# A change to a kernel

A Trainium2 kernel in raw Bass. Each change is traced through the code before it is run; then its result is given, and at the end why.

## The inputs

From the reference program:

~~~python
D_MODEL = 1024
BATCH = 1
SEQ = 512
DEPTH = 2
CHUNK = 64
N_MIXERS = 2
N_A = (DEPTH + 1) // 2
N_B = DEPTH // 2
D_RNN = D_MODEL
RG_BLOCKS = 4
RG_BW = D_RNN // RG_BLOCKS
CONV_W = 4
RG_C = 8.0
SB_HEADS = 16
SB_HEAD_DIM = D_MODEL // SB_HEADS
Q_BLOCK = 128
D_FF = int(math.ceil(8 * D_MODEL / 3 / 256) * 256)
RMS_EPS = 1e-6
DEPTH_2 = 1
GRID_W = 64
HEAD_DIM = 64
NA_HEADS = 8
NA_KH_MAX = 8
NA_KW = 16
NA_QBLK = 16
NA_BAND = 2 * NA_KW
NA_W = NA_HEADS * HEAD_DIM
GQA_HEADS = 8
GQA_KV_HEADS = 2
GQA_QBLK = 128
ROPE_THETA = 10000.0
GQA_Q_W = GQA_HEADS * HEAD_DIM
GQA_KV_W = GQA_KV_HEADS * HEAD_DIM
MEM_TOKENS = 256
MEM_HEADS = 4
MEM_HEAD_DIM = 128
MEM_W = MEM_HEADS * MEM_HEAD_DIM
N_BRANCH = 3
BRANCH_WIDTH = 512
GATE_W = N_BRANCH * D_MODEL
IN_W = 3 * NA_W + GQA_Q_W + 2 * GQA_KV_W + MEM_W + GATE_W
N_EXPERTS = 16
EC_CAPACITY_FACTOR = 2
D_FF_EXPERT = 1024
LN_EPS = 1e-5
DN_ALPHA = (2 * DEPTH_2) ** 0.25
DN_BETA = (8 * DEPTH_2) ** -0.25
NEG_INF = -1e30
def setup_inputs(seed=0):
    out = dict(first_inputs(seed))
    for name, value in second_inputs(seed + 1).items():
        if name != "x":
            out[name + "_2"] = value
    return out
def setup_inputs(seed=0):
    import zlib
    import numpy as np
    out = dict(_drawn_inputs(seed))
    spreads = {}
    factors = {'norm_mix_g': 2.92,
     'a_b_r': 8.0,
     'a_b_i': 8.0,
     'b_gate_2': 8.0,
     'na_rpb_2': 29.273,
     'gqa_q_gain_2': 8.0,
     'gqa_k_gain_2': 8.0,
     'ln2_b_2': 2.75}
    for name, (base, spread) in spreads.items():
        noise = np.random.default_rng([zlib.crc32(name.encode()), seed]).standard_normal(out[name].shape)
        drawn = base * np.exp(spread * noise) if base else spread * noise
        out[name] = __import__('jax').numpy.asarray(drawn.astype(out[name].dtype))
    for name, factor in factors.items():
        out[name] = (out[name] * factor).astype(out[name].dtype)
    return out
~~~

## The kernel

This version passes the check below. Parts that the changes do not touch are left out, as marked.

~~~python
import math
from collections import namedtuple
from contextlib import ExitStack
import numpy as np
import concourse.bass as bass
from concourse import mybir
F = mybir.dt.float32
R = mybir.dt.float32r
B16 = mybir.dt.bfloat16
ALU = mybir.AluOpType
ACT = mybir.ActivationFunctionType
AX = mybir.AxisListType
T = 512
D = 1024
DC = 8
FF = 2816
FH = 11
# ... lines 18 to 20 left out
NRAW = 6
# ... lines 22 to 27 stand in the diff
NRING = 16
# ... lines 29 to 40 left out
NVEC = _at
# ... lines 42 to 48 left out
NORMS = (("gmix", 0), ("gffn", 0), ("gmix", 8), ("gffn", 8), ("gfin", 0))
# ... lines 50 to 52 left out
class Signal:
    def __init__(self, sem, known, step=1):
        self.sem, self.known, self.step, self.n, self.at = sem, known, step, 0, {}
    def did(self, *event):
        self.n += self.step
        self.at[event] = self.n
        return self.sem, self.step
    def also(self, *event):
        self.at[event] = self.n
    def __call__(self, *event):
        return self.sem, self.known[event] if self.known is not None else 1
Group = namedtuple("Group", "units total n rhs fresh k0")
Part = namedtuple("Part", "u first tiles ends")
class Order:
    def __init__(self):
# ... lines 68 to 74 stand in the diff
        b = self.free.pop(0)
        self.bank[key], self.before[key] = b, self.freed.get(b)
    def release(self, key, signal, *event):
        b = self.bank[key]
        assert b not in self.free
        self.freed[b] = (signal, event)
        self.free.append(b)
    def only(self, *which):
        self.free = list(which)
    def unit(self, name, idx, tiles):
        self.units.append((name, idx, tiles))
        return len(self.units) - 1
    def group(self, key, units, rhs, fresh=False, n=T, k0=0):
        parts = [u if isinstance(u, Part) else Part(self.unit(*u), 0, u[2], True) for u in units]
        self.groups[key] = Group(parts, sum(p.tiles for p in parts), n, rhs, fresh, k0)
        self.claim(*key)
    def tiles(self, key, k0, k1):
        g, k = self.groups[key], 0
# ... lines 93 to 100 stand in the diff
        self.group(key, units, rhs, fresh, n, k0)
        self.tiles(key, 0, self.groups[key].total)
    def lin_steps(self, key, units, rhs, done, fresh=False, n=T, size=4):
        self.group(key, units, rhs, fresh, n)
        total = self.groups[key].total
        for k in range(0, total, size):
            self.tiles(key, k, min(k + size, total))
            if k + size >= total:
                done()
# ... lines 110 to 115 stand in the diff
            next(gen, None)
def finish(gen):
    for _ in gen:
        pass
def rglru_order(o):
    def x(c):
        o.lin(("x", c), [("win", (8 + c,), 8)], "h")
    def x_scaled(c):
        o.add("x_scaled", c)
        o.release(("x", c), "scaled", "x", c)
# ... lines 126 to 132 stand in the diff
        o.add("gates", n, u)
# ... lines 134 to 148 left out
    def out(c, last):
# ... lines 150 to 157 stand in the diff
    halves = [("win", (8, slice(None), slice(4 * i, 4 * i + 4)), 4) for i in range(2)]
    o.group(("x", 0), halves, "h", True)
# ... lines 160 to 272 left out
    o.release(("rs", n), "root", "rs", n)
# ... lines 274 to 301 stand in the diff
            for i in range(3):
# ... lines 303 to 356 left out
        o.freed[b] = ("soft", ("t", DC - 1, b // 3))
    o.only(0, 1, 2, 3, 4, 5, 6, 7)
# ... lines 359 to 377 stand in the diff
            halves()
            o.tiles(key, 1, 8)
        else:
            key = ("out", 1, c, "last")
            o.lin(key, [Part(u, c % 4 // 2, 1, c % 4 == 2)], "o", fresh=c == 0, k0=DC - 1)
# ... lines 383 to 390 stand in the diff
    o.claim("mask2")
# ... lines 392 to 403 left out
        o.bank[key], o.before[key] = b, obank[b]
# ... lines 405 to 410 left out
    def gate(g, d, size=4):
# ... lines 412 to 416 left out
    def branch(g, d, size=4):
# ... lines 418 to 423 left out
    def branches(g, size=4):
# ... lines 425 to 438 left out
        units = [(g, u) for g in groups for u in range(g["n"])]
# ... lines 440 to 460 left out
    def rope(name, tile, size=4):
# ... lines 462 to 489 left out
    for h in range(4):
# ... lines 491 to 496 left out
        o.release(("mk", h), "scaled", "mk", h)
    for t in range(2):
# ... lines 499 to 505 stand in the diff
# ... lines 506 to 636 left out
        o.freed[b] = obank[b]
# ... lines 638 to 646 left out
# ... lines 647 to 653 stand in the diff
def experts_order(o, us):
# ... lines 655 to 781 left out
        for half in range(2):
# ... lines 783 to 855 left out
    for half in range(2):
        for c in range(0, DC, 2):
            o.add("out", half, c)
def whole_order():
# ... lines 860 to 864 left out
# ... lines 865 to 870 stand in the diff
    S = {}
    with ExitStack() as ctx:
        def sb(name, shape, dt=F, cx=None):
            return (cx or ctx).enter_context(nc.sbuf_tensor(name, shape, dt))
        def signal(name, step=1):
            S[name] = Signal(ctx.enter_context(nc.semaphore("s_" + name)), plan[name] if plan is not None else None, step)
            return S[name]
        PS = ctx.enter_context(nc.psum_tensor("PS", [128, 8, 512], F))
        X = sb("X", [128, DC, T])
# ... lines 880 to 885 left out
        SM = sb("SM", [128, 16])
# ... lines 887 to 889 left out
        RS = sb("RS", [128, T], F, dense)
# ... lines 891 to 893 left out
        HH = sb("HH", [128, DC, T], R, dense)
        HL = sb("HL", [128, DC, T], R, dense)
        RAW = [sb(f"RAW{i}", [128, 1024], F, dense) for i in range(NLATE)]
# ... lines 897 to 900 left out
        WH = [sb(f"WH{i}", [128, 1024], R, dense) for i in range(NSPL)]
        WL = [sb(f"WL{i}", [128, 1024], R, dense) for i in range(NSPL)]
        GX = sb("GX", [128, 2, T], F, dense)
        ph = ExitStack()
# ... lines 905 to 917 left out
        WM = sb("WM", [128, T], R, pa)
        pa.close()
# ... lines 920 to 925 stand in the diff
            ML[l] = sb(f"ML{l}", [128, FH, T], R, ph)
# ... lines 927 to 932 stand in the diff
        OL = sb("OL", [128, DC, T], R, ph)
        QK = [sb(f"QK{i}", [128, 3, T], F, ph) for i in range(2)]
# ... lines 935 to 939 left out
        ph = ExitStack()
        YP = [sb(f"YP{i}", [128, 2, 4, T], R, ph) for i in range(2)]
        ACC = sb("ACC", [128, DC, T], F, ph)
# ... lines 943 to 957 left out
        PG = [sb(f"PG{i}", [128, T], F, pg) for i in range(4)]
# ... lines 959 to 961 left out
        NV, BI = [None] * 2, [None] * 2
# ... lines 963 to 973 left out
        GH = sb("GH", [128, DC, T], R, ph)
        GL = sb("GL", [128, DC, T], R, ph)
# ... lines 976 to 996 left out
        PE = sb("PE", [128, 4, 256], R, px)
        HG = [sb("HG", [128, 512], F, px)[:, :], C[:, CST["ones"] + 2048:CST["ones"] + 2560]]
        HT = [t.rearrange("p (c n) -> p c n", n=128) for t in HG]
        late = [sb(f"SL{i}", [128, 2048], F, px) for i in (15, 10, 11)]
# ... lines 1001 to 1010 left out
        SL = early + late + once + x_slots
# ... lines 1012 to 1014 left out
        SD = sb("SD", [128, 3, 4], F, px)
# ... lines 1016 to 1020 left out
        d_raw = [signal(f"d_raw{i}", 16) for i in range(NRAW)]
# ... lines 1022 to 1025 left out
        lin, red, att, tr, ex = (signal(n) for n in ("lin", "red", "att", "tr", "ex"))
        whs, hi, sq, root, gate, soft, prob, turn, silu, yout, xnat, lnx = (signal(n) for n in (
            "whs", "hi", "sq", "root", "gate", "soft", "prob", "turn", "silu", "yout", "xnat", "lnx"))
        wlo, summed, lo, rsv, scaled, conv, xup, turned, stick, smax, masked, gated, roped, route, xs, mul, ln = (
# ... lines 1030 to 1035 stand in the diff
            return C[:, CST[n] + a:CST[n] + a + w]
# ... lines 1037 to 1044 left out
        RQ = {f"q{c}": AF[:, 8 * (c % 2):8 * (c % 2) + 8] for c in range(4)}
        ROPE = {"k": (KS[:, 0, :], KS[:, 1, :])}
        for c in range(4):
            ROPE[f"q{c}"] = YP[1][:, 0, c, :], YP[1][:, 1, c, :]
# ... lines 1049 to 1056 stand in the diff
            return PS[:, o.bank[key], :]
# ... lines 1058 to 1065 left out
        def freed(*key):
            name, event = o.before[key]
            return S[name](*event)
# ... lines 1069 to 1083 left out
        where.update((i, j) for j, i in enumerate(ring))
        issue = ring[:NEARLY] + [SPARE[0][0]] + ring[NEARLY:NEARLY + 2] + [SPARE[1][0], SPARE[2][0]] + ring[NEARLY + 2:]
        turns = [where[i] for i in range(len(SL))]
        for i in range(len(SL), len(loads)):
            while i > spare.get(turns[0], i):
                turns.pop(0)
            where[i] = turns.pop(0)
            turns.append(where[i])
# ... lines 1092 to 1104 stand in the diff
                    src = src.rearrange("c p n -> p c n")
                elif by_k or name == "wout" and isinstance(idx[0], slice):
                    src = src.rearrange("c p a n -> p c a n")
# ... lines 1108 to 1114 stand in the diff
                    e.wait_ge(*lin(*o.last(("br", 0, DC - 1))))
                elif n == 7:
                    e.wait_ge(*lo("g", DC - 1))
# ... lines 1118 to 1142 left out
                else:
                    dst = SL[j][:, :].rearrange("p (e f n) -> p e f n", e=2, f=2)
# ... lines 1145 to 1152 left out
        def pool_program(e):
# ... lines 1154 to 1156 left out
                e.memset(XB[i][:, 0:4], 0.0).then_inc(*pool.did("pad", i))
# ... lines 1158 to 1163 stand in the diff
                    e.tensor_tensor(RI[p][:, 1, :], RI[p][:, 1, :], XC[2 * (n % 2) + p][:, :], ALU.mult).then_inc(
# ... lines 1165 to 1203 left out
                elif kind == "x_turn":
                    tb, = a
                    e.wait_ge(*tr("xt", tb, 1))
                    e.wait_ge(*hi("xh", tb))
                    e.tensor_tensor(XL[:, tb, :], XF[:, tb, :], XH[:, tb, :].bitcast(F), ALU.subtract).then_inc(
                        *xnl.did(tb))
                elif kind == "branch" and a[0] == 1:
# ... lines 1211 to 1220 stand in the diff
                e.wait_ge(*sa(n, c - 1))
                e.tensor_tensor(SA[:, :], SA[:, :], SQ[:, c % 2, :], ALU.add).then_inc(*sa.did(n, c))
        def x_ready(e, n, c):
            if n == 0:
                e.wait_ge(*d_x[c]())
            else:
# ... lines 1227 to 1237 stand in the diff
            e.wait_ge(*smax("m", *key))
            e.activation(P, Sc, ACT.Exp, bias=SM[:, 4 * k + 1:4 * k + 2], scale=scale,
                         accum_out=SM[:, 4 * k + 2:4 * k + 3]).then_inc(*prob.did(*key))
        def act_turn(e, key, dst, n):
            e.wait_ge(*tr(*key))
            e.activation(dst, bank(*key)[:, 0:128 * n].rearrange("p (j q) -> p j q", j=n), ACT.Copy).then_inc(
                *turn.did(*key))
        def act_program(e):
            for c in range(DC):
                e.dma_start(X[:, c, :], I["x"][:, c, :]).then_inc(*d_x[c].did())
            for kind, *a in o.steps:
# ... lines 1249 to 1252 left out
                elif kind == "high":
                    n, c = a
                    name, i = NORMS[n]
# ... lines 1256 to 1266 stand in the diff
                    for c in range(DC):
                        e.activation(S0[:, c, :], X[:, c, :], ACT.Square).then_inc(*sq.did(0, c))
                    e.activation(SM[:, 0:1], vec("eps", 0), ACT.Sqrt).then_inc(*gate.did("lam", 3))
# ... lines 1270 to 1323 left out
                elif kind == "gelu":
                    n, = a
                    for p in range(2):
                        e.wait_ge(*scaled("gt", 2 * n + p))
                        e.activation(GG[p][:, :], GG[p][:, :], ACT.Gelu_apprx_tanh).then_inc(*gate.did("gelu", n, p))
                elif kind == "scan_out":
                    n, *ps = a
                    for p in ps or range(2):
                        e.wait_ge(*conv("y", n, p))
# ... lines 1333 to 1340 stand in the diff
                elif kind == "scores":
                    c, _ = a
# ... lines 1343 to 1539 left out
                elif kind == "out" and a[1] % 4 == 0:
                    half, c = a
                    e.wait_ge(*tr("ot", half, c))
                    for y in range(2):
                        e.activation(X[:, c + y, 256 * half:256 * half + 256], bank("ot", half, c)[:, 256 * y:256 * y + 256],
                                     ACT.Identity, bias=vec("l2b", c + y), scale=vec("l2g", c + y)).then_inc(
                            *lnx.did("out", half, c + y))
                    if half and c == 4:
                        for z in (0, 4):
                            e.wait_ge(*lnx("out", 1, z + 1))
                            e.dma_start(OUT[z:z + 2, :, 256:512].rearrange("c p n -> p c n"), X[:, z:z + 2, 256:512]).then_inc(
# ... lines 1551 to 1559 stand in the diff
        def dve_scaled(e, dst, src, done, event, m=1.0, r=None):
            r = RS[:, 0:T] if r is None else r
            e.wait_ge(*lin(*done))
            if m == 1.0:
                e.tensor_tensor(dst, src, r, ALU.mult).then_inc(*scaled.did(*event))
            else:
                e.scalar_tensor_tensor(out=dst, in0=src, scalar=m, in1=r, op0=ALU.mult, op1=ALU.mult).then_inc(
                    *scaled.did(*event))
# ... lines 1568 to 1580 left out
        def dve_program(e):
            for kind, *a in o.steps:
# ... lines 1583 to 1586 left out
# ... lines 1587 to 1596 stand in the diff
# ... lines 1597 to 1665 left out
                elif kind == "add_x":
# ... lines 1667 to 1669 left out
                    e.wait_ge(*lin(*o.last(key)))
                    if m == 1.0:
                        e.tensor_tensor(X[:, c, :], X[:, c, :], bank(*key), ALU.add).then_inc(*xup.did(*key))
                    else:
                        e.scalar_tensor_tensor(out=X[:, c, :], in0=bank(*key), scalar=m, in1=X[:, c, :], op0=ALU.mult,
# ... lines 1675 to 1687 stand in the diff
# ... lines 1688 to 1955 left out
                    e.tensor_reduce(m4, lg, AX.X, ALU.add).then_inc(*route.did("sum"))
# ... lines 1957 to 1994 left out
                    e.tensor_tensor(PQ[:, :], bank("pos")[:, 0:128], CH[:, :].bitcast(F), ALU.mult).then_inc(
                        *route.did("pq"))
# ... lines 1997 to 2058 left out
                elif kind == "out" and a[1] % 4:
                    half, c = a
                    e.wait_ge(*tr("ot", half, c))
                    for y in range(2):
                        e.tensor_scalar(X[:, c + y, 256 * half:256 * half + 256], bank("ot", half, c)[:, 256 * y:256 * y + 256],
                                        vec("l2g", c + y), vec("l2b", c + y), ALU.mult, ALU.add).then_inc(
                            *ln.did("out", half, c + y))
        def pe_tiles(e, key, k0, k1):
# ... lines 2067 to 2073 stand in the diff
                            e.wait_ge(*wlo("u", u))
                        if k == 0 and o.before[key]:
                            e.wait_ge(*freed(*key))
                        xh, xl = pe_operand(e, g, key, g.k0 + k)
# ... lines 2078 to 2081 left out
                        if t == nt - 1 and ends:
                            m.then_inc(*lin.did("u", u))
                            if k == g.total - 1:
                                lin.also("g", *key)
# ... lines 2086 to 2091 stand in the diff
                    e.wait_ge(*lo("h", {"x": 0, "g": 1 + 2 * key[1], "qkv": 2, "qm": 4}[key[0]], k))
                return HH[:, k, :], HL[:, k, :]
            if g.rhs == "y":
                if g.fresh:
                    e.wait_ge(*lo("y", k))
# ... lines 2097 to 2122 left out
        def pe_program(e):
# ... lines 2124 to 2129 stand in the diff
                        m = e.matmul(bank("warm0"), WM[:, 0:128], WM[:, :], start=True, stop=True)
# ... lines 2131 to 2141 left out
                        *red.did("rs", n))
# ... lines 2143 to 2149 stand in the diff
                            if o.before["ri", n, p, w]:
# ... lines 2151 to 2219 left out
                elif kind == "natural":
# ... lines 2221 to 2225 left out
                    else:
                        _, c, j = key
                        e.wait_ge(*scaled("nv", c))
                        pe_turn(e, key, [NB[:, cb, 128 * hf:128 * hf + 128] for cb in (2 * j, 2 * j + 1) for hf in range(2)])
                elif kind == "mv":
# ... lines 2231 to 2237 stand in the diff
                            mh, ml = (M[:, k, 128 * t:128 * t + 128] for M in (MMH, MML))
# ... lines 2239 to 2345 left out
                elif kind == "residual":
                    for tb in range(4):
                        for h in range(2):
                            if o.before["mix", tb, h]:
                                e.wait_ge(*freed("mix", tb, h))
                            for c in range(4):
                                if tb == 0:
                                    e.wait_ge(*xup("final", 4 * h + c))
                                e.matmul(bank("mix", tb, h)[:, 128 * c:128 * c + 128], rows(tb, h)[:, c, :], ident,
# ... lines 2355 to 2361 stand in the diff
                    for tb in tbs:
                        xh, xl = (G[:, k, 128 * tb:128 * tb + 128] for G in (GH, GL))
# ... lines 2364 to 2614 left out
    half = 32
# ... lines 2616 to 2623 left out
        st = np.clip(col - 8, 0, 48)
# ... lines 2625 to 2635 left out
    vec = np.zeros((128, NVEC), np.float32)
# ... lines 2637 to 2676 left out
        "wg": np.stack([_tiles(w) for w in f["ffn_w_gate"]]),
        "wu": np.stack([_tiles(w) for w in f["ffn_w_up"]]),
        "wd": np.stack([np.stack([_tiles(w[:1408]), _tiles(w[1408:])]) for w in wd]),
        "wqkv": _tiles(f["b_w_qkv"][0]),
        "wbo": _tiles(f["b_w_out"][0]),
# ... lines 2682 to 2705 left out
~~~

## The check

Each version is built for the chip and then run in the instruction-level simulator with its race detector on. The run must end, and the outputs must be finite and agree with the reference within bounds. A version can fail by a data race, a semaphore race, a deadlock, NaN or inf, wrong values, a read of memory that it has not written, or a refusal by the build. The simulator fills memory that was never written with NaN and refuses most reads of bytes that still belong to an earlier tile.

## Change 1, to the kernel above

~~~diff
--- before.py
+++ after.py
@@ -22,6 +22,8 @@
 NLATE = 4
 NSPL = 3
 AHEAD = 2
+HALVES = 2 * NSPL
+W11, T1, T3, W22, W21, T2, T4 = range(7)
 NE = 16
 CAP = 64
 NEARLY = 10
@@ -68,7 +70,7 @@
         self.steps, self.units, self.groups = [], [], {}
         self.bank, self.before = {}, {}
         self.free, self.freed = list(range(8)), {}
-        self.rounded, self.parted = set(), set()
+        self.rounded, self.parted, self.first_unit = set(), set(), {}
     def add(self, *step):
         self.steps.append(step)
     def claim(self, *key):
@@ -93,8 +95,8 @@
         for p in g.units:
             a, b = max(k, k0), min(k + p.tiles, k1)
             if a < b:
-                if a == k and p.first == 0 and p.u + AHEAD not in self.parted:
-                    self.add("split_low" if p.u + AHEAD in self.rounded else "split", p.u + AHEAD)
+                if a == k and p.first == 0:
+                    self.add("ahead", p.u)
                 self.add("mm", key, a, b)
             k += p.tiles
     def lin(self, key, units, rhs, fresh=False, n=T, k0=0):
@@ -110,6 +112,39 @@
             yield
     def last(self, key):
         return "g", *key
+    def size(self, u):
+        return 1 if self.units[u][0] == "st" else 2
+    def settle(self):
+        self.pos, p = [], 0
+        for u in range(len(self.units)):
+            p += p % self.size(u)
+            self.pos.append(p)
+            p += self.size(u)
+        steps, self.steps, v = self.steps, [], AHEAD
+        for s in steps:
+            if s[0] != "ahead":
+                self.steps.append(s)
+                continue
+            while v < len(self.units) and self.pos[v] + self.size(v) <= self.pos[s[1]] + HALVES:
+                self.split(v)
+                v += 1
+    def split(self, u):
+        name, idx, _ = self.units[u]
+        if name != "st":
+            if u not in self.parted:
+                self.add("split_low" if u in self.rounded else "split", u)
+            return
+        l, i, j = idx
+        if i % FH == 0 and j == W11:
+            self.add("sum", l, i, T1)
+            self.add("sum", l, i, T3)
+        self.add("split", u)
+        if j == T1:
+            self.add("sum", l, i, T2)
+        elif j == W21:
+            self.add("sum", l, i, T4)
+        elif j in (T2, T4) and (i + 1) % FH:
+            self.add("sum", l, i + 1, T1 if j == T2 else T3)
 def step(gen, n=1):
     for _ in range(n):
         if gen is not None:
@@ -126,7 +161,7 @@
     def gates(n):
         u = len(o.units)
         o.units.append(("wri", (n,), 8))
-        o.add("split", u + AHEAD)
+        o.add("ahead", u)
         for p in range(2):
             for w in range(2):
                 o.claim("ri", n, p, w)
@@ -150,8 +185,7 @@
         key = ("out", 0, c, "last") if last else ("out", 0, c)
         add_x(o, key, c)
         if last or c > 3:
-            o.add("high", 1, c)
-            o.add("low", 1, c)
+            normal(o, 1, c)
     o.claim("warm0")
     o.add("warm0")
     o.release(("warm0",), "red", "warm0")
@@ -274,28 +308,64 @@
 def add_x(o, key, c, mul=1.0):
     o.add("add_x", key, c, mul)
     o.release(key, "xup", *key)
+def normal(o, n, c):
+    o.add("high", n, c)
+    if n in (1, 3):
+        o.add("differ" if c < 4 else "combine", n, c % 4)
+    o.add("low", n, c)
+    if n in (1, 3) and c > 3:
+        o.add("combine_low", n, c % 4)
 def ffn_order(o, layer, norm):
+    def outputs(i):
+        o.add("outputs", layer, i)
+        for b in "cba":
+            o.release((b, layer, i), "scaled", b, layer, i)
     for half in range(2):
         for f in range(FH):
             i = half * FH + f
-            o.lin(("g", layer, i), [("wg", (layer, i), 8)], "h", fresh=i == 0)
-            o.group(("u", layer, i), [("wu", (layer, i), 8)], "h")
-            k = 6 if layer else 4
-            o.tiles(("u", layer, i), 0, k)
+            u = [o.unit("st", (layer, i, j), 4) for j in range(7)][0]
+            o.first_unit[layer, i] = u
+            pair = next(([n, n + 1] for m in (3, 4, 8) for n in o.free[:m] if n + 1 in o.free[:m]))
+            three = pair + [n for n in o.free if n not in pair][:1]
+            for b, n in zip("abc", three):
+                o.free.remove(n)
+                o.bank[b, layer, i], o.before[b, layer, i] = n, o.freed.get(n)
+            def product(j, k0=0, k1=4):
+                if k0 == 0:
+                    o.add("ahead", u + j)
+                o.add("product", layer, i, j, k0, k1)
+            product(W11)
             if i == 0:
+                product(T1, 0, 3)
+                o.add("first", layer, i)
+                product(T3, 0, 3)
+                product(W21, 0, 3)
+                for j in (T1, T3, W21):
+                    product(j, 3, 4)
+                product(W22)
+                product(T2)
                 rest(o, norm - 1)
-            o.tiles(("u", layer, i), k, 8)
-            o.add("swiglu", layer, half, f)
-            o.release(("g", layer, i), "scaled", "g", layer, i)
-            o.release(("u", layer, i), "scaled", "u", layer, i)
+            else:
+                if f:
+                    outputs(i - 1)
+                product(T1)
+                o.add("first", layer, i)
+                product(T3)
+                if f:
+                    o.add("swiglu", layer, half, f - 1)
+                product(W22)
+                product(W21)
+                product(T2)
+            product(T4)
+        outputs(i)
+        o.add("swiglu", layer, half, f)
         for c in range(DC):
             key = ("d", layer, half, c)
             o.lin(key, [("wd", (layer, half, c, slice(None), slice(0, 6)), 6),
                         ("wd", (layer, half, c, slice(None), slice(6, 11)), 5)], ("m", layer, half), fresh=c == 0)
             add_x(o, key, c)
             if half == 1:
-                o.add("high", norm, c)
-                o.add("low", norm, c)
+                normal(o, norm, c)
 def sb_order(o):
     def project():
         for c in range(DC):
@@ -359,19 +429,13 @@
     added = []
     def halves():
         while added:
-            c = added.pop(0)
-            o.add("high", 3, c)
-            o.add("low", 3, c)
+            normal(o, 3, added.pop(0))
     for c in range(DC):
         key = ("out", 1, c)
         if c % 4 == 0:
             u = o.unit("wbo", (slice(c, c + 3, 2), slice(None), DC - 1), 2)
         if c == DC - 1:
-            o.group(key, [("wbo", (c,), 8)], "o")
-            u = len(o.units) - 1 + AHEAD
-            o.parted.add(u)
-            o.add("split_high", u)
-            o.tiles(key, 0, 8)
+            o.lin(key, [("wbo", (c,), 8)], "o")
         elif c % 2:
             o.group(key, [("wbo", (c,), 8)], "o")
             o.tiles(key, 0, 1)
@@ -383,8 +447,6 @@
         add_x(o, key, c)
         added.append(c)
     halves()
-    o.add("split_low", u)
-    o.awaited = u
 def mixer2_order(o):
     o.late = len(o.units)
     o.claim("mask")
@@ -499,7 +561,7 @@
         o.claim("mv", t)
     for j in range(4):
         u = o.unit("wmkv", (slice(4, 8), slice(None), slice(2 * j, 2 * j + 2)), 8)
-        o.add("split", u + AHEAD)
+        o.add("ahead", u)
         o.add("mv", j, u)
         if j > 1:
             step(kg, 1)
@@ -647,7 +709,7 @@
     us = []
     for k in range(DC):
         us.append(o.unit("w2o", (slice(None), slice(None), k), 8))
-        o.add("split", us[k] + AHEAD)
+        o.add("ahead", us[k])
         if k < 5:
             o.add("mix", k, us[k], range(4), (0, 1))
     return us
@@ -865,6 +927,7 @@
     us = mixer2_order(o)
     o.n_dense = len(o.units)
     experts_order(o, us)
+    o.settle()
     return o
 def program(nc, I, OUT, plan, stop=None):
     o = whole_order()
@@ -920,6 +983,7 @@
         TA = [sb(f"TA{i}", [128, 3, T], F, ph) for i in range(2)]
         ph.close()
         MH, ML, G1, S1, U1 = [None] * 2, [None] * 2, [None] * 2, [None] * 2, [None] * 2
+        SH, SO = [None] * 2, [None] * 2
         for l in range(2):
             ph = ExitStack()
             MH[l] = sb(f"MH{l}", [128, FH, T], R, ph)
@@ -927,6 +991,8 @@
             G1[l] = sb(f"G1{l}", [128, 2, T], F, ph)
             S1[l] = sb(f"S1{l}", [128, 2, T], F, ph)
             U1[l] = sb(f"U1{l}", [128, 2, T], F, ph)
+            SH[l] = sb(f"SH{l}", [128, 4, 3, 256], R, ph)
+            SO[l] = sb(f"SO{l}", [128, 4, 3, 256], R, ph)
             ph.close()
         ph = ExitStack()
         OH = sb("OH", [128, DC, T], R, ph)
@@ -1030,6 +1096,7 @@
             signal(n) for n in ("wlo", "summed", "lo", "rsv", "scaled", "conv", "xup", "turned", "stick", "smax",
                                 "masked", "gated", "roped", "route", "xs", "mul", "ln"))
         sa, pool, acc, xnl, back = (signal(n) for n in ("sa", "pool", "acc", "xnl", "back"))
+        wsum, differ, comb, kept = (signal(n) for n in ("wsum", "differ", "comb", "kept"))
         def vec(n, i=0):
             return V[:, VEC[n] + i:VEC[n] + i + 1]
         def cst(n, a=0, w=128):
@@ -1049,8 +1116,28 @@
         BEFORE = {"q0": "k", "q1": "q0", "q2": "q1", "q3": "q2"}
         NT = [t[:, :].rearrange("p (j n) -> p j n", n=128) for t in (ST, SA)]
         units, nu = o.units, len(o.units)
-        raw_of = [u % NRAW if u < o.late else (u - o.late) % NLATE for u in range(nu)]
-        user = [max((v for v in range(u) if raw_of[v] == raw_of[u]), default=None) for u in range(nu)]
+        fetch, fetch_of = [], {}
+        for u, (name, idx, nt) in enumerate(units):
+            if u == o.late:
+                late_fetch = len(fetch)
+            if name != "st":
+                fetch_of[u] = len(fetch)
+                fetch.append((u, name, idx, nt, u))
+            elif idx[2] == W11:
+                l, i, _ = idx
+                fetch_of["g", l, i], fetch_of["u", l, i] = len(fetch), len(fetch) + 1
+                fetch.append((("g", l, i), "wg", (l, i), 8, u + T4))
+                fetch.append((("u", l, i), "wu", (l, i), 8, u + T2))
+        raw_of = {f[0]: n % NRAW if n < late_fetch else (n - late_fetch) % NLATE for n, f in enumerate(fetch)}
+        before_in, last_by = [], {}
+        for f in fetch:
+            before_in.append(last_by.get(raw_of[f[0]]))
+            last_by[raw_of[f[0]]] = f[4]
+        held, holder = [], {}
+        for u in range(nu):
+            mine = [(o.pos[u] + x) % HALVES for x in range(o.size(u))]
+            held.append(sorted({holder[h] for h in mine if h in holder}))
+            holder.update((h, u) for h in mine)
         def rows(tb, h):
             return X[:, 4 * h:4 * h + 4, 128 * tb:128 * tb + 128]
         def bank(*key):
@@ -1092,13 +1179,23 @@
             issue.append(i)
         def slot(i):
             return where[i]
+        def split_slot(W, u):
+            h = o.pos[u] % HALVES
+            return W[h // 2][:, 512 * (h % 2):512 * (h % 2) + 512 * o.size(u)]
+        def weights(l, i, which):
+            g, up = (RAW[raw_of[m, l, i]] for m in "gu")
+            return {W11: g[:, 0:512], T2: g[:, 0:512], W21: g[:, 512:1024], T4: g[:, 512:1024], W22: up[:, 512:1024],
+                    T3: up[:, 0:512], T1: GX[:, i % 2, :]}[which]
+        def unscaled(u):
+            name, idx, nt = units[u]
+            return weights(*idx) if name == "st" else RAW[raw_of[u]][:, 0:nt * 128]
         def sp_program(e):
             e.dma_start(V[:, :], I["vec"]).then_inc(*d_vec.did())
-            for u, (name, idx, nt) in enumerate(units):
-                if u == 2:
+            for n, (u, name, idx, nt, _) in enumerate(fetch):
+                if n == 2:
                     e.wait_ge(*d_x[2]())
-                if user[u] is not None:
-                    e.wait_ge(*wlo("u", user[u]))
+                if before_in[n] is not None:
+                    e.wait_ge(*wlo("u", before_in[n]))
                 src = I[name][idx]
                 by_k = name == "wmkv" and len(idx) == 3
                 if name in ("wbo", "w2o") and len(idx) == 3 and isinstance(idx[2], int):
@@ -1108,7 +1205,7 @@
                 dst = RAW[raw_of[u]][:, 0:nt * 128]
                 dst = (dst.rearrange("p (c a b) -> p c a b", c=4, a=2) if by_k or name == "wout" and isinstance(idx[0], slice)
                        else dst.rearrange("p (a b) -> p a b", a=nt))
-                e.dma_start(dst, src).then_inc(*d_raw[raw_of[u]].did(u))
+                e.dma_start(dst, src).then_inc(*d_raw[raw_of[u]].did(*(u if isinstance(u, tuple) else (u,))))
             for n, i in enumerate(issue):
                 j, src = slot(i), loads[i]
                 if n == 0:
@@ -1158,6 +1255,20 @@
             for kind, *a in o.steps:
                 if kind == "high" and a[0]:
                     pool_norm(e, *a)
+                elif kind == "differ":
+                    n, m = a
+                    x_ready(e, n, m)
+                    e.tensor_tensor(S1[n // 2][:, m // 2, 256 * (m % 2):256 * (m % 2) + 256], X[:, m, 256:512], X[:, m, 0:256],
+                                    ALU.subtract).then_inc(*differ.did(n, m))
+                elif kind == "sum":
+                    pool_sum(e, *a)
+                elif kind == "outputs":
+                    l, i = a
+                    G, U = G1[l][:, i % 2, 256:512], U1[l][:, i % 2, :]
+                    e.wait_ge(*scaled("c", l, i))
+                    e.tensor_tensor(G, G, RS[:, 256:512], ALU.mult).then_inc(*pool.did("fg", l, i))
+                    e.wait_ge(*scaled("b", l, i))
+                    e.tensor_tensor(U, U, RS[:, :], ALU.mult).then_inc(*pool.did("fu", l, i))
                 elif kind == "sigmoid" and a[2] == 1:
                     n, p, _ = a
                     e.wait_ge(*gate("ri", n, p, 1))
@@ -1211,10 +1322,27 @@
                     _, d = a
                     e.wait_ge(*gated("br", 1, d))
                     e.tensor_tensor(ACC[:, d, :], ACC[:, d, :], GX[:, d % 2, :], ALU.add).then_inc(*acc.did(1, d))
+        def pool_sum(e, l, i, which):
+            u, W = o.first_unit[l, i], [weights(l, i, w) for w in range(7)]
+            if which == T1:
+                e.wait_ge(*d_raw[raw_of["g", l, i]]("g", l, i))
+                e.wait_ge(*d_raw[raw_of["u", l, i]]("u", l, i))
+                before = (l, i - 2) if i > 1 else (l - 1, 2 * FH + i - 2)
+                if before in o.first_unit:
+                    e.wait_ge(*wlo("u", o.first_unit[before] + T1))
+                e.tensor_tensor(W[T1], W[W11], RAW[raw_of["u", l, i]][:, 0:512], ALU.add).then_inc(*wsum.did(l, i, T1))
+            elif which == T3:
+                e.tensor_tensor(W[T3], RAW[raw_of["u", l, i]][:, 0:512], W[W22], ALU.add).then_inc(*wsum.did(l, i, T3))
+            elif which == T2:
+                e.wait_ge(*wlo("u", u + W11))
+                e.wait_ge(*wsum(l, i, T3))
+                e.tensor_tensor(W[T2], W[T3], W[W11], ALU.add).then_inc(*wsum.did(l, i, T2))
+            else:
+                e.wait_ge(*wlo("u", u + W21))
+                e.wait_ge(*wsum(l, i, T2))
+                e.tensor_tensor(W[T4], W[T2], W[W21], ALU.add).then_inc(*wsum.did(l, i, T4))
         def pool_norm(e, n, c):
             e.wait_ge(*sq(n, c))
-            if (n, c) == (3, 5):
-                e.wait_ge(*wlo("u", o.awaited))
             if c == 0:
                 e.tensor_copy(SA[:, :], SQ[:, 0, :]).then_inc(*sa.did(n, 0))
             else:
@@ -1227,11 +1355,18 @@
                 e.wait_ge(*xup(*((None, ("out", 0, c) if c > 3 else ("out", 0, c, "last"), ("d", 0, 1, c), ("out", 1, c) if c % 2 else ("out", 1, c, "last"),
                                   ("d", 1, 1, c))[n])))
         def act_split(e, u):
-            n = units[u][2] * 128
-            e.wait_ge(*d_raw[raw_of[u]](u))
-            if u >= NSPL:
-                e.wait_ge(*lin("u", u - NSPL))
-            e.activation(WH[u % NSPL][:, 0:n], RAW[raw_of[u]][:, 0:n], ACT.Copy).then_inc(*whs.did("u", u))
+            name, idx, nt = units[u]
+            n = nt * 128
+            if name != "st":
+                e.wait_ge(*d_raw[raw_of[u]](u))
+            elif idx[2] in (W11, W21, W22):
+                m = ("u" if idx[2] == W22 else "g", *idx[:2])
+                e.wait_ge(*d_raw[raw_of[m]](*m))
+            else:
+                e.wait_ge(*wsum(*idx))
+            for v in held[u]:
+                e.wait_ge(*lin("u", v))
+            e.activation(split_slot(WH, u)[:, 0:n], unscaled(u), ACT.Copy).then_inc(*whs.did("u", u))
         def act_softmax(e, key, P, Sc, k, scale, free):
             if free is not None:
                 e.wait_ge(*free)
@@ -1256,11 +1391,29 @@
                     x_ready(e, n, c)
                     if n + c == 0:
                         e.wait_ge(*d_vec())
-                    e.activation(HH[:, c, :], X[:, c, :], ACT.Copy, scale=vec(name, i + c)).then_inc(*hi.did("h", n, c))
+                    w = slice(0, 256 if n in (1, 3) and c < 4 else T)
+                    e.activation(HH[:, c, w], X[:, c, w], ACT.Copy, scale=vec(name, i + c)).then_inc(*hi.did("h", n, c))
                     if n:
                         if c >= 2:
                             e.wait_ge(*sa(n, c - 2))
                         e.activation(SQ[:, c % 2, :], X[:, c, :], ACT.Square).then_inc(*sq.did(n, c))
+                elif kind == "combine":
+                    n, m = a
+                    l, (name, i) = n // 2, NORMS[n]
+                    e.wait_ge(*differ(n, m))
+                    e.activation(SH[l][:, m, 2, :], S1[l][:, m // 2, 256 * (m % 2):256 * (m % 2) + 256], ACT.Copy,
+                                 scale=vec(name, i + m)).then_inc(*hi.did("s3", n, m))
+                    e.wait_ge(*comb("n2", n, m))
+                    e.activation(SH[l][:, m, 0:2, :].rearrange("p a n -> p (a n)"), G1[l][:, m % 2, :], ACT.Copy).then_inc(
+                        *hi.did("n52", n, m))
+                    e.wait_ge(*comb("n3", n, m))
+                    e.activation(HH[:, m, 256:512], U1[l][:, m % 2, 0:256], ACT.Copy).then_inc(*hi.did("n3", n, m))
+                elif kind == "first":
+                    l, i = a
+                    if i == 0:
+                        e.wait_ge(*lo("s", 1 + 2 * l, 3))
+                    e.wait_ge(*lin("u", o.first_unit[l, i] + W11))
+                    e.activation(S1[l][:, i % 2, 0:256], bank("a", l, i)[:, 0:256], ACT.Copy).then_inc(*kept.did(l, i))
                 elif kind == "squares":
                     e.dma_start(C[:, :], I["cst"]).then_inc(*d_cst.did("c"))
                     e.dma_start(WRT[:, :, :], I["wrt"]).then_inc(*d_cst.did())
@@ -1333,8 +1486,10 @@
                         e.activation(YH[:, 2 * n + p, :], TA[p][:, 1, :], ACT.Copy).then_inc(*hi.did("y", 2 * n + p))
                 elif kind == "swiglu":
                     l, half, f = a
-                    z, i = f % 2, half * FH + f
-                    e.wait_ge(*scaled("g", l, i))
+                    i = half * FH + f
+                    z = i % 2
+                    e.wait_ge(*scaled("a", l, i))
+                    e.wait_ge(*pool("fg", l, i))
                     e.activation(S1[l][:, z, :], G1[l][:, z, :], ACT.Silu).then_inc(*silu.did("f", l, i))
                     e.wait_ge(*mul("f", l, i))
                     e.activation(MH[l][:, f, :], U1[l][:, z, :], ACT.Copy).then_inc(*hi.did("m", l, half, f))
@@ -1551,9 +1706,9 @@
                                 *d_end.did(1, z))
         def dve_split(e, u):
             n = units[u][2] * 128
-            wh, wl, raw = WH[u % NSPL][:, 0:n], WL[u % NSPL][:, 0:n], RAW[raw_of[u]][:, 0:n]
+            wh, wl = (split_slot(W, u)[:, 0:n] for W in (WH, WL))
             e.wait_ge(*whs("u", u))
-            e.tensor_tensor(wl, raw, wh.bitcast(F), ALU.subtract).then_inc(*wlo.did("u", u))
+            e.tensor_tensor(wl, unscaled(u), wh.bitcast(F), ALU.subtract).then_inc(*wlo.did("u", u))
         def dve_low(e, dst, src, high, *event):
             e.wait_ge(*hi(*event))
             e.tensor_tensor(dst, src, high.bitcast(F), ALU.subtract).then_inc(*lo.did(*event))
@@ -1587,10 +1742,42 @@
                 elif kind == "low":
                     n, c = a
                     name, i = NORMS[n]
+                    w = slice(0, 256 if n in (1, 3) and c < 4 else T)
                     e.wait_ge(*hi("h", n, c))
-                    e.scalar_tensor_tensor(out=HL[:, c, :], in0=X[:, c, :], scalar=vec(name, i + c),
-                                           in1=HH[:, c, :].bitcast(F), op0=ALU.mult, op1=ALU.subtract).then_inc(
+                    e.scalar_tensor_tensor(out=HL[:, c, w], in0=X[:, c, w], scalar=vec(name, i + c),
+                                           in1=HH[:, c, w].bitcast(F), op0=ALU.mult, op1=ALU.subtract).then_inc(
                         *lo.did("h", n, c))
+                elif kind == "combine":
+                    n, m = a
+                    c, l, (name, i) = m + 4, n // 2, NORMS[n]
+                    gm, gc = vec(name, i + m), vec(name, i + c)
+                    n5, n2 = G1[l][:, m % 2, 0:256], G1[l][:, m % 2, 256:512]
+                    n3, x22 = U1[l][:, m % 2, 0:256], U1[l][:, m % 2, 256:512]
+                    x_ready(e, n, c)
+                    e.tensor_scalar(x22, X[:, c, 256:512], gc, None, ALU.mult).then_inc(*comb.did("x22", n, m))
+                    e.wait_ge(*comb("x22", n, m))
+                    e.scalar_tensor_tensor(out=n5, in0=X[:, m, 256:512], scalar=gm, in1=x22, op0=ALU.mult,
+                                           op1=ALU.subtract).then_inc(*comb.did("n5", n, m))
+                    e.wait_ge(*comb("n5", n, m))
+                    e.scalar_tensor_tensor(out=n2, in0=X[:, m, 0:256], scalar=gm, in1=n5, op0=ALU.mult,
+                                           op1=ALU.subtract).then_inc(*comb.did("n2", n, m))
+                    e.wait_ge(*comb("n2", n, m))
+                    e.scalar_tensor_tensor(out=n3, in0=X[:, c, 0:256], scalar=gc, in1=n2, op0=ALU.mult,
+                                           op1=ALU.subtract).then_inc(*comb.did("n3", n, m))
+                elif kind == "combine_low":
+                    n, m = a
+                    l, (name, i) = n // 2, NORMS[n]
+                    e.wait_ge(*hi("s3", n, m))
+                    e.scalar_tensor_tensor(out=SO[l][:, m, 2, :], in0=S1[l][:, m // 2, 256 * (m % 2):256 * (m % 2) + 256],
+                                           scalar=vec(name, i + m), in1=SH[l][:, m, 2, :].bitcast(F), op0=ALU.mult,
+                                           op1=ALU.subtract).then_inc(*comb.did("s3", n, m))
+                    e.wait_ge(*hi("n52", n, m))
+                    e.tensor_tensor(SO[l][:, m, 0:2, :].rearrange("p a n -> p (a n)"), G1[l][:, m % 2, :],
+                                    SH[l][:, m, 0:2, :].rearrange("p a n -> p (a n)").bitcast(F), ALU.subtract).then_inc(
+                        *comb.did("n52", n, m))
+                    e.wait_ge(*hi("n3", n, m))
+                    e.tensor_tensor(HL[:, m, 256:512], U1[l][:, m % 2, 0:256], HH[:, m, 256:512].bitcast(F),
+                                    ALU.subtract).then_inc(*lo.did("s", n, m))
                 elif kind == "squares":
                     for c in range(1, DC):
                         e.wait_ge(*sq(0, c))
@@ -1675,13 +1862,31 @@
                                                op1=ALU.add).then_inc(*xup.did(*key))
                 elif kind == "swiglu":
                     l, half, f = a
-                    z, i = f % 2, half * FH + f
-                    dve_scaled(e, G1[l][:, z, :], bank("g", l, i), o.last(("g", l, i)), ("g", l, i))
-                    dve_scaled(e, U1[l][:, z, :], bank("u", l, i), o.last(("u", l, i)), ("u", l, i))
-                    e.wait_ge(*scaled("u", l, i))
+                    i = half * FH + f
+                    z = i % 2
+                    e.wait_ge(*pool("fu", l, i))
                     e.wait_ge(*silu("f", l, i))
                     e.tensor_tensor(U1[l][:, z, :], U1[l][:, z, :], S1[l][:, z, :], ALU.mult).then_inc(*mul.did("f", l, i))
                     dve_low(e, ML[l][:, f, :], U1[l][:, z, :], MH[l][:, f, :], "m", l, half, f)
+                elif kind == "outputs":
+                    l, i = a
+                    G, U, P = (t[l][:, i % 2, :] for t in (G1, U1, S1))
+                    a_, b_, c_ = (o.bank[b, l, i] for b in "abc")
+                    two = "p (y n) -> p y n"
+                    e.wait_ge(*kept(l, i))
+                    e.wait_ge(*lin("u", o.first_unit[l, i] + T4))
+                    e.tensor_tensor(U[:, 0:256], PS[:, c_, 0:256], P[:, 0:256], ALU.subtract).then_inc(*comb.did("v", l, i))
+                    e.wait_ge(*comb("v", l, i))
+                    e.tensor_tensor(P.rearrange(two, y=2), PS[:, b_, :].rearrange(two, y=2),
+                                    U[:, 0:256].unsqueeze(1).to_broadcast([128, 2, 256]), ALU.add).then_inc(
+                        *comb.did("yz", l, i))
+                    e.wait_ge(*comb("yz", l, i))
+                    e.tensor_tensor(G[:, 256:512], PS[:, c_, 256:512], P[:, 256:512], ALU.subtract).then_inc(
+                        *scaled.did("c", l, i))
+                    e.tensor_tensor(U.rearrange(two, y=2), PS[:, a_:b_ + 1, 256:512],
+                                    P[:, 0:256].unsqueeze(1).to_broadcast([128, 2, 256]), ALU.add).then_inc(
+                        *scaled.did("b", l, i))
+                    e.tensor_tensor(G[:, 0:256], PS[:, a_, 0:256], RS[:, 0:256], ALU.mult).then_inc(*scaled.did("a", l, i))
                 elif kind == "sb_consts":
                     e.tensor_copy(IB[:, 0:128], ident).then_inc(*stick.did("ident"))
                     e.tensor_copy(IB[:, 128:256], cst("nmask")).then_inc(*stick.did("consts"))
@@ -2067,7 +2272,7 @@
             g, k = o.groups[key], 0
             out = bank(*key)[:, 0:g.n]
             for u, first, nt, ends in g.units:
-                wh, wl = WH[u % NSPL], WL[u % NSPL]
+                wh, wl = split_slot(WH, u), split_slot(WL, u)
                 for t in range(nt):
                     if k0 <= k < k1:
                         if t == 0:
@@ -2086,6 +2291,32 @@
                         elif k == g.total - 1:
                             m.then_inc(*lin.did("g", *key))
                     k += 1
+        def pe_product(e, l, i, j, k0, k1):
+            n, u = 1 + 2 * l, o.first_unit[l, i] + j
+            b, x = {W11: ("a", 0), W21: ("a", 0), W22: ("a", 1), T1: ("b", 0), T3: ("b", 1), T2: ("c", 0), T4: ("c", 1)}[j]
+            out = bank(b, l, i)[:, 256 * x:256 * x + 256]
+            wh, wl = split_slot(WH, u), split_slot(WL, u)
+            if k0 == 0:
+                e.wait_ge(*wlo("u", u))
+                if j in (W21, W22):
+                    e.wait_ge(*kept(l, i))
+                elif j in (W11, T1, T2) and o.before[b, l, i]:
+                    e.wait_ge(*freed(b, l, i))
+            for k in range(k0, k1):
+                if i == 0:
+                    e.wait_ge(*(lo("h", n, k) if j == W11 else lo("h", n, 4 + k) if j in (W21, T4) else lo("s", n, k)))
+                if j in (T1, T2, T3):
+                    s = {T1: 0, T2: 1, T3: 2}[j]
+                    xh, xl = SH[l][:, k, s, :], SO[l][:, k, s, :]
+                else:
+                    c, t = {W11: (k, 0), W22: (k, 256), W21: (4 + k, 0), T4: (4 + k, 256)}[j]
+                    xh, xl = HH[:, c, t:t + 256], HL[:, c, t:t + 256]
+                w = slice(128 * k, 128 * k + 128)
+                e.matmul(out, wh[:, w], xh, start=j in (W11, T1, T2) and k == 0, stop=False, skip_group_check=True)
+                e.matmul(out, wh[:, w], xl, start=False, stop=False, skip_group_check=True)
+                m = e.matmul(out, wl[:, w], xh, start=False, stop=k == 3, skip_group_check=True)
+                if k == 3:
+                    m.then_inc(*lin.did("u", u))
         def pe_operand(e, g, key, k):
             if g.rhs == "h":
                 if g.fresh:
@@ -2124,6 +2355,8 @@
             for kind, *a in o.steps:
                 if kind == "mm":
                     pe_tiles(e, *a)
+                elif kind == "product":
+                    pe_product(e, *a)
                 elif kind == "warm0":
                     e.wait_ge(*pool("warm"))
                     for i in range(NWARM):
@@ -2143,7 +2376,7 @@
                 elif kind == "gates":
                     n, u = a
                     e.wait_ge(*wlo("u", u))
-                    wh, wl = WH[u % NSPL], WL[u % NSPL]
+                    wh, wl = split_slot(WH, u), split_slot(WL, u)
                     for p in range(2):
                         for w in range(2):
                             out = bank("ri", n, p, w)
@@ -2231,7 +2464,7 @@
                     j, u = a
                     e.wait_ge(*wlo("u", u))
                     for k in (2 * j, 2 * j + 1):
-                        wh, wl = (W[u % NSPL][:, :].rearrange("p (c a b) -> p a c b", c=4, a=2)[:, k % 2] for W in (WH, WL))
+                        wh, wl = (split_slot(W, u).rearrange("p (c a b) -> p a c b", c=4, a=2)[:, k % 2] for W in (WH, WL))
                         for t in range(2):
                             if k == 0 and o.before["mv", t]:
                                 e.wait_ge(*freed("mv", t))
@@ -2355,7 +2588,7 @@
                                          start=c == 0, stop=False, is_transpose=True, skip_group_check=True)
                 elif kind == "mix":
                     k, u, tbs, halves = a
-                    wh, wl = WH[u % NSPL], WL[u % NSPL]
+                    wh, wl = split_slot(WH, u), split_slot(WL, u)
                     if tbs[0] == 0:
                         e.wait_ge(*wlo("u", u))
                         e.wait_ge(*lo("g", k))
~~~

### Trace

1. Hunks in order.
- Constants: `HALVES` = 6, product indices `W11..T4` = 0..6.
- `Order`: `first_unit`; "ahead" markers; `size`, `settle`, `split` place splits by half-slot position and add "sum" steps.
- `gates`, `mv`, `w2o`: "split" becomes "ahead".
- `normal`: adds "differ", "combine", "combine_low" for norms 1 and 3.
- `ffn_order`: seven 4-tile "st" units per `i`, banks a, b adjacent plus c.
- `sb_order`: early split and `o.awaited` removed.
- New `SH`, `SO` [128,4,3,256]; four semaphores.
- `fetch`, `raw_of`, `before_in`, `held`, `split_slot`, `weights`.
- New GpSimd, ScalarE, VectorE and TensorE branches.

2. Algebra. A are k-tiles 0–3, B tiles 4–7; 1 and 2 are token halves. "combine" gives n5 = A2−B2, n2 = A1−A2+B2, n3 = B1−n2, s3 = A2−A1. Sums: T1 = g1+u1, T3 = u1+u2, T2 = g1+u1+u2, T4 = T2+g2.
- P = g1·A1 is kept; a0 = g1A1+g2B1, the gate for half 1.
- v = c0−P = (u1+u2)(A1−A2+B2)+g1(B2−A2).
- b0+v = u1A1+u2(A1−A2+B2); adding a1 = u2(B1−A1+A2−B2) gives u1A1+u2B1, correct.
- b1+v = (u1+u2)B2+g1(B2−A2) = z. Adding y gives a result to check against `U[:, 256:512]`, which is `PS[b_, 256:512]` + `P[0:256]` = b1+y = u1A2+u2A2+u2B2−u2A2 = u1A2+u2B2, correct.
- c1−z = (g1+g2+u1+u2)B2−z = g1A2+g2B2, correct.

All four quadrants match.

3. PSUM bits. `start` is set only for W11, T1, T2, each the first matmul in its bank. The Trainium skill, "PSUM — Partial Sum Buffer", states that such a matmul clears the whole bank's bits, so T3, W22 and T4 overwrite their disjoint columns and W21 adds onto W11. Program order holds: W11 first, T1 before T3, T2 before T4, for `i == 0` too. Can "first" read bank a while W21 or W22 writes it? Both carry `e.wait_ge(*kept(l, i))`. `a_:b_ + 1` spans two banks since `pair` is [n, n+1].

4. Slots. All sizes sum to even before an FFN, so unit u+j sits at p+j with p even. "ahead u" splits units with pos + size ≤ pos[u]+6. Each half is reused six positions later and `held` waits on `lin` for that unit, whose product lies earlier in the steps. For i=0: T4 (p+6) is split at "ahead T1" and holds W11's half, already issued. Unit (1,T3) at p+9 is split at "ahead W21" (p+4) and waits on `lin` of W22 (p+3), which for i=0 is issued after `product(W21, 0, 3)`. TensorE's W22 needs only `wlo` of earlier splits and `lo("s", n, 3)`. Those lie earlier on ScalarE and VectorE, so no cycle forms.

5. Sums against splits. (i+1, T1) is summed after the split of (i, T2), T3 after (i, T4). At i=11, `i % FH == 0` adds both before W11; at i=10 `(i + 1) % FH` is 0 and skips them. T3 overwrites `up[:, 0:512]`, which T1 read just before on GpSimd in the same partitions, with no wait. This is a write after a read on one engine; sum T3 itself reads that same view and overwrites it in place. T2 waits on `wlo(W11)` and `wsum(T3)`, which also covers T1's read of g1. T4 waits on `wlo(W21)` and `wsum(T2)`, writing `g[:, 512:1024]` in place.

6. RAW reuse. The g buffer frees at `wlo(u+T4)`, the up buffer at `wlo(u+T2)`. Up is read by sums T1, T3 and T2 (before split T2), split T3 and split W22 (earlier on VectorE and ScalarE). The semaphore counts in order, so both close. With NRAW = 6 a fetch waits on one six fetches back, already split.

7. `GX[:, i % 2, :]`. The write waits on `wlo` of T1 two trips back; for l=1, i=0 that is (0, 20). For l=0 there is no earlier user in the printed lines. The later "branch" user sits far downstream; its VectorE lines are left out.

8. Are `SH`/`SO` and `G1`/`U1`/`S1` free when "differ" and "combine" first write them? They live in a phase stack opened after `ph.close()`, so they take the addresses of the preceding phase: the recurrent buffers through `TA` for l=0, and `OH`, `OL`, `QK` for l=1. Before the change the first write to `G1`/`U1`/`S1` came in "swiglu", after all of the mixer. Now "differ" (3, 0) writes `S1[1]` after `xup("out", 1, 0, "last")` only, while later output projections still read `OH`/`OL`. Offsets per partition: `MH` 22528 bytes, `ML` 22528, `G1` from 45056, `S1` from 49152, `U1` from 53248, `SH` from 57344, `SO` to 81920. `OH`+`OL` end at 32768, below 45056, so the live operands overlap only `MH`/`ML`. `QK` spans 32768–45056. Buffers above that are left out; they are attention scratch, finished before the last k-tile `DC - 1` that every "last" group waits on. For layer 0, `YH`/`YL` placement is left out.

9. Inside "combine". Slot m%2 is rewritten at m+2. VectorE's "combine_low" m reads `G1`/`U1` earlier on the same engine, after waiting on `hi("n52")` and `hi("n3")`, so ScalarE's reads are covered. Order for layer 0: "differ" m comes with c<4 "last"; ScalarE waits on `differ(n, m)`, and the `X[:, m]` update is on VectorE. If a c>3 `normal` preceded its "differ" in the steps, ScalarE's "combine" would wait on `differ`, which GpSimd reaches only after its wait on the `sq` of "high" m, behind "combine" on ScalarE, so it would not be reachable; the call order is left out. `HH[:, m, 256:512]` is written after `xup` of an output projection, behind all earlier `HH` readers on TensorE.

10. "first" overwrites `S1[:, i%2, 0:256]`. For i=0 it waits on `lo("s", n, 3)`, after every "combine_low" read of `S1`. For i=1, the same engine order carries it. For i≥2 the slot was read by `mul(i-2)`, which ScalarE awaited in swiglu i−2. Across halves swiglu 10 precedes first 11, parity `i % 2` throughout.

11. "outputs". `RS` on VectorE follows `rest` on that engine; GpSimd reads it after `scaled("c")`. `rest` precedes outputs(0). `U[:, 0:256]` is read at "yz", and `comb("yz")` is awaited before the rewrite. `G` of trip i−2 was read by Silu, awaited via `silu`; `U` by the `MH` copy, awaited in `dve_low`. Silu overwrites `P` after `scaled("a")`, the last reader. Each instruction has one PSUM input; GpSimd touches only SBUF.

12. Removed `o.awaited` wait guarded an early split that no longer exists. Space: the FFN phase grows to 81920 bytes; the mixer-2 phase already holds `YP` 32768, `ACC` 16384, `GH`/`GL` 32768, the same 81920 before its other buffers.

13. No certain fault appears. The riskiest accesses are the early writes to `S1`/`G1`/`U1` in reused phase memory, closed for l=1 by the offsets and `x_ready`, and the read of bank a, closed by `kept`. A pass is forecast.

Verdict before the run: it passes the check (chance of passing: 66 in 100).

### Result

The version passed the check. It also gave the right result on a Trainium2 chip.

## Why change 1 passed

A near version failed with a data race:

~~~text
PsumBankConflict: PSUM bank conflict (core 0): Activation READ(PS) and the earlier PE WRITE(PS) both use PSUM bank 6, partitions 0-31, and nothing orders them: the earlier instruction is PE instruction #742 and engine Activation is only synchronized with PE instructions through #739.
Prior Instruction I-9743 :  PE Matmult out=[dt.float32@PS_set+3328:[[4096, 128], [1, 256]]] in=[dt.float32r@HH_set+1792:[[4096, 128], [1, 256]], dt.float32r@WL1_set+896:[[1024, 128], [1, 128]]] start_tensor_calc=False stop_tensor_calc=True tile_size=(128, 128) tile_position=(0, 0)  update:S[s_lin]++1
[cut]
~~~

From that version to this one:

~~~diff
--- before.py
+++ after.py
@@ -326,5 +326,6 @@
             u = [o.unit("st", (layer, i, j), 4) for j in range(7)][0]
             o.first_unit[layer, i] = u
-            three = sorted(o.free[:2]) + o.free[2:3]
+            pair = next(([n, n + 1] for m in (3, 4, 8) for n in o.free[:m] if n + 1 in o.free[:m]))
+            three = pair + [n for n in o.free if n not in pair][:1]
             for b, n in zip("abc", three):
                 o.free.remove(n)
@@ -336,10 +337,11 @@
             product(W11)
             if i == 0:
-                for j in (T1, T3, W22):
-                    product(j, 0, 3)
+                product(T1, 0, 3)
                 o.add("first", layer, i)
-                for j in (T1, T3, W22):
+                product(T3, 0, 3)
+                product(W21, 0, 3)
+                for j in (T1, T3, W21):
                     product(j, 3, 4)
-                product(W21)
+                product(W22)
                 product(T2)
                 rest(o, norm - 1)
@@ -1882,5 +1884,5 @@
                     e.tensor_tensor(G[:, 256:512], PS[:, c_, 256:512], P[:, 256:512], ALU.subtract).then_inc(
                         *scaled.did("c", l, i))
-                    e.tensor_tensor(U.rearrange(two, y=2), PS[:, a_:b_ + 1:b_ - a_, 256:512],
+                    e.tensor_tensor(U.rearrange(two, y=2), PS[:, a_:b_ + 1, 256:512],
                                     P[:, 0:256].unsqueeze(1).to_broadcast([128, 2, 256]), ALU.add).then_inc(
                         *scaled.did("b", l, i))
@@ -2297,5 +2299,5 @@
             if k0 == 0:
                 e.wait_ge(*wlo("u", u))
-                if j == W21:
+                if j in (W21, W22):
                     e.wait_ge(*kept(l, i))
                 elif j in (W11, T1, T2) and o.before[b, l, i]:
~~~

The place most exposed is PSUM bank a. "first" on ScalarE reads `bank("a", l, i)[:, 0:256]` in a branch that waits, of TensorE's signals, only on `lin("u", o.first_unit[l, i] + W11)`, while W21 and W22 write the same bank, at columns 0:256 and 256:512. The Trainium skill, "PSUM — Partial Sum Buffer", gives the rule: two engines on one bank and quadrant collide even at disjoint columns. The line that closes it is `if j in (W21, W22): e.wait_ge(*kept(l, i))`.

The near version had `if j == W21`, so W22 did not wait; at `i == 0` its tiles 0 to 2 stood before "first" in the steps and tile 3 after it. The message fits W22: the write is at `PS_set+3328` = 6·512 + 256, bank 6, columns 256:512; it reads `HH_set+1792` = 3·512 + 256, k = 3 with t = 256; `WL1_set+896` = 512 + 3·128 is the last tile of a half slot; it carries `stop_tensor_calc=True` and the `s_lin` increment. At `i == 0` the three matmuls of W22's last tile follow the last matmul of T3, which fits #739: the split of T1 for i = 1, placed before "first", waits for T3. The only ScalarE instruction that reads bank a is "first", so it is the reader. Message and skill agree.

With the new wait in the old order, TensorE would stop at W22 for "first", while ScalarE would stand before "first" in splits that wait for the last tiles of T1 and T3, issued after W22; moving "first" ahead removes that cycle. The passing order puts it right after `product(T1, 0, 3)`, and `product(W22)` last but two among the products. The chip run also gave the right result.

The trace in hindsight. Step 3 decided it: it asked whether "first" can read bank a while W21 or W22 writes it, and closed on `e.wait_ge(*kept(l, i))`, the line the near version lacked for W22.

Step 2 holds: b1 = (u1+u2)(A2−A1), and b1+y = (u1+u2)(A2−A1)+u1A1+u2(A1−A2+B2) = u1A2+u2B2, as the trace has it.

Step 4 is false in two details. At `i == 0` not every awaited product lies earlier in the steps: the splits of W11, T1 and T3 for i = 1 wait for T1, T3 and W22, whose last tiles come after those splits. W22 also needs `kept(l, i)`, not only `wlo` and `lo`; "first" stands before those splits on ScalarE, so there is still no cycle.

Step 11 calls `scaled("a")` the last reader of `P`. That instruction reads bank a and `RS`; the last reader of `P` is `scaled("b")`, just before it on VectorE, so the wait still covers it.

Steps 7, 8, 9 and 12 rested on left-out lines (`GX`, `YH`/`YL`, buffers above `QK`, call order, space). The pass settles them for this run.

To carry over. When a change packs several matmul products into one PSUM bank and another engine reads part of it between them, check that every later matmul into that bank waits for the read, including those at disjoint columns, and that the read comes earlier in the step order.
